# A change to a kernel

A Trainium2 kernel in raw Bass. Each change is traced through the code before it is run; then its result is given, and at the end why.

## The inputs

From the reference program:

~~~python
D_MODEL = 1024
BATCH = 1
SEQ = 512
DEPTH = 1
CHUNK = 64
Q_BLOCK = 128
HEAD_DIM = 64
H_FOX = 8
H_CHK = 8
W_FOX = H_FOX * HEAD_DIM
W_CHK = H_CHK * HEAD_DIM
LEFT_CHUNKS = 8
MAX_REL = 128
N_REL = 2 * MAX_REL + 1
N_BRANCH = 2
D_FF = 4 * D_MODEL
EPS = 1e-6
NEG = -1e30
N_IN = 3 * W_FOX + H_FOX + 3 * W_CHK + N_BRANCH * D_MODEL
SPLITS = tuple(np.cumsum([W_FOX, W_FOX, W_FOX, H_FOX, W_CHK, W_CHK, W_CHK]).tolist())
DEPTH_2 = 2
N_EVEN = (DEPTH_2 + 1) // 2
N_ODD = DEPTH_2 // 2
DN_ALPHA = (2.0 * DEPTH_2) ** 0.25
DN_BETA = (8.0 * DEPTH_2) ** -0.25
LN_EPS = 1e-5
RMS_EPS = 1e-6
GLA_HEADS = 4
GLA_DK = 64
GLA_DV = 128
GLA_GATE_RANK = 16
GLA_TAU = 16.0
GLA_QK = GLA_HEADS * GLA_DK
GLA_V = GLA_HEADS * GLA_DV
GLA_SPLITS = (GLA_QK, GLA_QK, GLA_V, GLA_V, GLA_GATE_RANK)
GLA_IN = sum(GLA_SPLITS)
GLA_OFFSETS = tuple(int(o) for o in np.cumsum(GLA_SPLITS)[:-1])
RW_HEADS = 8
RW_N = 64
RW_W = RW_HEADS * RW_N
RW_DECAY_RANK = 64
RW_A_RANK = 64
RW_GATE_RANK = 160
def setup_inputs(seed=0):
    out = dict(first_inputs(seed))
    for name, value in second_inputs(seed + 1).items():
        if name != "x":
            out[name + "_2"] = value
    return out
def setup_inputs(seed=0):
    import zlib
    import numpy as np
    out = dict(_drawn_inputs(seed))
    spreads = {}
    factors = {'norm1': 7.732,
     'norm2': 3.188,
     'gla_gate_b_2': 7.721,
     'gla_norm_g_2': 8.0,
     'rwkv_w2_2': 2.979,
     'rwkv_a0_2': 8.0,
     'rwkv_k_k_2': 8.0,
     'rwkv_k_a_2': 8.0,
     'rwkv_r_k_2': 3.261,
     'rwkv_ln_g_2': 8.0,
     'rwkv_ln_b_2': 8.0,
     'mla_q_norm_g_2': 8.0,
     'mla_w_q_b_2': 3.131,
     'mla_kv_norm_g_2': 8.0}
    for name, (base, spread) in spreads.items():
        noise = np.random.default_rng([zlib.crc32(name.encode()), seed]).standard_normal(out[name].shape)
        drawn = base * np.exp(spread * noise) if base else spread * noise
        out[name] = __import__('jax').numpy.asarray(drawn.astype(out[name].dtype))
    for name, factor in factors.items():
        out[name] = (out[name] * factor).astype(out[name].dtype)
    return out
~~~

## The kernel

This version passes the check below. Parts that the changes do not touch are left out, as marked.

~~~python
import math
from contextlib import ExitStack
import numpy as np
import concourse.bass as bass
from concourse import mybir
F32 = mybir.dt.float32
F32R = mybir.dt.float32r
BF16 = mybir.dt.bfloat16
I32 = mybir.dt.int32
ACT = mybir.ActivationFunctionType
ALU = mybir.AluOpType
AX = mybir.AxisListType
P = 128
T = 512
D = 1024
KD = D // P
# ... lines 17 to 28 left out
    def __init__(self, sem):
        self.sem, self.base = sem, 0
    def at(self, n):
        return self.sem, n + self.base
class Chain:
    def __init__(self, eng, signal, before=0):
        self.eng, self.counter, self.before, self.n = eng, signal, before, 0
# ... lines 36 to 40 left out
    def __init__(self, nc, ctx):
        self.nc, self.ctx, self.counters, self.stage_no, self.named = nc, ctx, {}, 0, 0
    def sb(self, ctx, name, shape, dtype=F32, side="left"):
        return ctx.enter_context(self.nc.sbuf_tensor(f"{name}_{self.stage_no}", shape, dtype, side=side))
    def alias(self, name, shape, dtype, at):
        return self.nc.alloc_sbuf_tensor_at(f"{name}_{self.stage_no}", shape, dtype, offset=at)
# ... lines 47 to 51 left out
    def sig(self, name):
        if name not in self.counters:
            self.counters[name] = Signal(self.ctx.enter_context(self.nc.semaphore(name)))
        return self.counters[name]
# ... lines 56 to 59 left out
def spread(ap, count, axis=1):
    shape = list(ap.shape)
    shape.insert(axis, count)
    return ap.unsqueeze(axis).broadcast_to(shape)
# ... lines 64 to 69 left out
    core.x = core.sb(ctx, "x", [P, KD, T])
    core.ident = core.sb(ctx, "ident", [P, P])
    core.ident16 = core.sb(ctx, "ident16", [P, P], BF16)
    core.ones = core.sb(ctx, "ones", [P, 32])
    core.mean_ones = core.sb(ctx, "mean_ones", [P, P])
    core.head_ones = core.sb(ctx, "head_ones", [P, P])
    core.centre = core.sb(ctx, "centre", [P, P])
    core.head_ident = core.sb(ctx, "head_ident", [P, HD])
    core.causal_mask = core.sb(ctx, "causal_mask", [P, P], BF16)
    core.chunk_mask = core.sb(ctx, "chunk_mask", [P, P], BF16)
    core.tri = core.sb(ctx, "tri", [P, 3, P])
    core.in_chunk = core.sb(ctx, "in_chunk", [P, CPT, HD])
    core.scan_keep = core.sb(ctx, "scan_keep", [P, T])
    core.pick_pair_head = core.sb(ctx, "pick_pair_head", [P, 4, P])
    core.of_own_half = core.sb(ctx, "of_own_half", [P, 2, HD])
# ... lines 85 to 92 left out
        for half in range(2):
            vectors += [(f"ln_g{layer}{half}", A["ln_g_2"][layer, half]),
                        (f"ln_b{layer}{half}", A["ln_b_2"][layer, half])]
    places, at = [], 0
    for name, src in vectors:
# ... lines 98 to 102 left out
    core.places, core.row_tiles = places, -(-at // P)
    core.vec = core.sb(ctx, "vec", [P, core.row_tiles * P])
    core.v = {name: core.vec[:, at:at + n] for name, _, at, n in places}
# ... lines 106 to 140 left out
    for n, src in enumerate((core.tri[:, 0, :], core.tri[:, 2, :])):
        chain.link(e.tensor_tensor(core.of_own_half[:, n, :], src[:, 0:HD], src[:, HD:P], ALU.add))
def activations(core, ctx):
    core.AH = core.sb(ctx, "act_hi", [P, KD, T], F32R)
    core.AL = core.sb(ctx, "act_lo", [P, KD, T], F32R)
class Span:
    def __init__(self, signal, n):
        self.sem, self.before = signal.sem, signal.base
        signal.base += n
# ... lines 150 to 157 stand in the diff
        assert n <= KD * P
    def raw_there(self):
        return [self.weights.landed_at(self.load)]
    def sources(self):
        return [(slice(0, self.n), self.weights.raw_of(self.load)[:, 0:self.n])]
class PairPart(Part):
    def __init__(self, weights, g, n, pair, which):
        super().__init__(weights, g, n, pair.loads[which in "cd"])
        self.pair, self.which = pair, which
    def raw_there(self):
        w, i = self.weights, self.pair.i
# ... lines 169 to 207 stand in the diff
        self.parts += pair.parts
        pair.loads[0].freed = [self.sums.at(4 * pair.i + 4), self.lo.at(pair.parts[0].g + 1)]
# ... lines 210 to 223 stand in the diff
            dst = self.raw_of(load)[:, first:first + load.kt * load.width].rearrange("p (k n) -> p k n", n=load.width)
# ... lines 225 to 231 stand in the diff
            self.load(e, i)
        self.issued = max(self.issued, n)
class Job:
    def __init__(self, weights, name, tiles, kt, pieces, group=1):
        self.name, self.tiles, self.kt, self.group = name, tiles, kt, group
        self.parts = [weights.add(kt, min(group, tiles - u), pieces(u)) for u in range(0, tiles, group)]
    def bind(self, operand, ready, epilogue):
        self.operand, self.ready, self.epilogue = operand, ready, epilogue
# ... lines 240 to 246 left out
    def factors(self, g, s, k):
        (w_hi, w_lo), at = g.split_of(self.part(s.u)), (s.u % self.group * self.kt + k) * P
        hi, lo = (x[:, s.cols] for x in self.operand(s, k))
        return (w_hi[:, at:at + P], hi), (w_hi[:, at:at + P], lo), (w_lo[:, at:at + P], hi)
class SevenJob(Job):
    def __init__(self, weights, name, tiles, kt, pieces):
        self.name, self.tiles, self.kt, self.group = name, tiles, kt, 1
        self.pairs = [weights.add_pair(kt, pieces(u), pieces(u + 1)) for u in range(0, tiles, 2)]
        self.parts = [part for pair in self.pairs for part in pair.parts]
    def bind_seven(self, seven):
        self.seven = seven
        for pair in self.pairs:
# ... lines 259 to 263 left out
class TokenJob(Job):
    def __init__(self, weights, name, kt, pieces, together=1):
        self.name, self.tiles, self.kt, self.group, self.together = name, NT, kt, NT, together
        self.parts = [weights.add(2, 1, pieces(k), T) for k in range(0, kt, 2)]
# ... lines 268 to 271 left out
    def factors(self, g, s, k):
        w_hi, w_lo = (w[:, k % 2 * T:k % 2 * T + T] for w in g.split_of(self.parts[k // 2]))
        hi, lo = (x[:, s.u * P:(s.u + 1) * P] for x in self.operand(s, k))
# ... lines 275 to 280 left out
EDGE = 4
class Sub:
    def __init__(self, job, u, cols, group=1):
        self.job, self.u, self.cols, self.group = job, u, cols, group
        self.pair = job.pairs[u // 2] if isinstance(job, SevenJob) else None
        self.starts = [job.starts(u, k) if cols.start == 0 else None for k in range(job.kt)]
        self.ends = [job.ends(u, k) if cols.stop == T else None for k in range(job.kt)]
class Gemm:
    BANKS, FEW = 6, 2
    def __init__(self, core, ctx, jobs, norms=(), first_parts=9, slots=5, few_banks=None, bank=None, given=0, few_first=None,
                 pair=None):
        self.core, self.ctx, self.weights, self.jobs, self.early = core, ctx, core.weights, jobs, first_parts
# ... lines 293 to 298 left out
        self.first, self.end = jobs[0].parts[0].g, jobs[-1].parts[-1].g + 1
        self.subs = []
# ... lines 301 to 321 left out
        self.bank = bank or [core.ps(ctx, f"acc{r}", [P, T]) for r in range(self.BANKS)]
        few, before = False, {}
        partial, made, made_act, acts, dves, found = 0, 0, 0, 0, 0, {}
        for n, s in enumerate(self.subs):
            few = (few or s.job is few_banks) and not (s.job is pair and s.u == 2)
            b = n % (self.FEW if few else States.ROOM if s.job is few_first else self.BANKS)
            s.n, s.acc, s.before = n, self.bank[b][:, s.cols], before.get(b)
            if s.pair is None:
                before[b] = lambda s=s: s.job.epilogue.emptied(self, s)
            elif s.group:
# ... lines 332 to 338 stand in the diff
                leader = s
            for k, part in enumerate(s.ends):
                if part:
                    part.ended_by, part.ended_in = n, None
                    if isinstance(s.job, TokenJob) and leader.group > 1 and k < s.job.kt - 1:
# ... lines 344 to 352 left out
            epilogue = s.job.epilogue
# ... lines 354 to 359 left out
        self.made, self.made_act = Span(core.sig("g_made_dve"), made), Span(core.sig("g_made_act"), made_act)
    def start_of(self, job):
        return next(s.n for s in self.subs if s.job is job)
    def last_sub(self, job, u):
        return [s for s in self.subs if s.job is job and s.u == u][-1]
    def sub_of(self, job, u, half):
        return next(s for s in self.subs if s.job is job and s.u == u and s.cols in (WHOLE, HALVES[half]))
    def act_of(self, s):
        return self.act.at(s.acts)
    def dve_of(self, s):
        return self.dve.at(s.dves)
    def dve_through(self, e, n):
        if n >= 0 and self.subs[n].dves:
# ... lines 373 to 379 stand in the diff
        return self.w_hi[slot], self.w_lo[slot]
    def freed_by(self, n):
        return [p for p, old in self.replaced() if old.ended_by == n and old.ended_in is None]
# ... lines 383 to 396 left out
    def split_high(self, e, part):
# ... lines 398 to 400 left out
        if part.g >= self.first + self.SLOTS:
            e.wait_ge(*w.used.at(part.g - self.SLOTS + 1))
        for at, src in part.sources():
            last = e.activation(self.split_of(part)[0][:, at], src, ACT.Copy)
        last.then_inc(w.hi.sem, 1)
    def split_low(self, e, part):
        w = self.weights
        e.wait_ge(*w.hi.at(part.g + 1))
        w_hi, w_lo = self.split_of(part)
        for at, src in part.sources():
            last = e.tensor_tensor(w_lo[:, at], src, w_hi[:, at].bitcast(F32), ALU.subtract)
        last.then_inc(w.lo.sem, 1)
    def multiply(self, e, group, between):
        w = self.weights
        kt = group[0].job.kt
        for k in range(kt):
            between(group[0].n + len(group) * k / kt, group[0].n + len(group) * (k + 1) / kt)
            for s in group:
                j, part = s.job, s.starts[k]
                if k == 0 and s.before:
                    e.wait_ge(*s.before())
# ... lines 422 to 424 left out
                first, second, third = j.factors(self, s, k)
# ... lines 426 to 428 left out
                if s.ends[k]:
                    last.then_inc(w.used.sem, 1)
                elif k == kt - 1:
                    last.then_inc(self.partial.sem, 1)
    def run(self, *hooks):
# ... lines 434 to 436 left out
        def _(e):
# ... lines 438 to 443 left out
        def _(e):
# ... lines 445 to 449 left out
        def _(e):
# ... lines 451 to 460 left out
        def _(e):
# ... lines 462 to 487 left out
        def _(e):
# ... lines 489 to 515 left out
class Hook:
# ... lines 517 to 529 left out
        return
    def gpsimd_first(self, e):
        return
# ... lines 533 to 539 stand in the diff
        name = core.name_of_next
        self.hi, self.lo = (core.alias(name(f"t_{s}"), [P, 4, 4, T // 2], F32R, at) for s, at in
                            (("hi", high_at), ("lo", low_at)))
# ... lines 543 to 557 stand in the diff
            e.wait_ge(*self.free)
        for k in range(4):
            if k == 0:
                e.wait_ge(*self.norm.lo_at(1, KD - 1))
                e.wait_ge(*self.norm.lo_at(1, KD - 2))
# ... lines 563 to 576 left out
        before = None
        s2, s1, s3, s4 = (self.S[:, n * T:(n + 1) * T] for n in range(4))
        for s in self.subs:
            pair, i = s.pair, s.pair.i
            (a11, a12), (a21, a22) = pair.blocks()
            if before:
                e.wait_ge(*w.sums.at(4 * i))
                e.wait_ge(*w.lo.at(before.parts[1].g + 1))
            else:
                e.wait_ge(*self.made.at(16))
            e.wait_ge(*w.landed_at(pair.loads[1]))
            e.tensor_tensor(s1, a21, a22, ALU.add).then_inc(w.sums.sem, 1)
            e.wait_ge(*w.landed_at(pair.loads[0]))
            e.wait_ge(*w.sums.at(4 * i + 1))
            e.tensor_tensor(s2, s1, a11, ALU.subtract).then_inc(w.sums.sem, 1)
            if before:
                e.wait_ge(*w.lo.at(before.parts[2].g + 1))
# ... lines 594 to 596 left out
            before = pair
    def halves(self, bank):
        return bank[:, 0:T // 2], bank[:, T // 2:T]
# ... lines 600 to 606 stand in the diff
            nonlocal step
            between(s.n + 2 * step / 7, s.n + 2 * (step + 1) / 7)
            step += 1
# ... lines 610 to 621 left out
        def room(n):
            if s.befores[n]:
                e.wait_ge(*s.befores[n]())
# ... lines 625 to 628 left out
        product(p1, a, 0, plain(0, first)).then_inc(w.made.sem, 1)
        room(1)
        product(p2, a, 1, plain(1, first)).then_inc(w.used.sem, 1)
        e.wait_ge(*w.lo.at(b.g + 1))
        product(p6, b, 0, sums(1)).then_inc(w.made.sem, 1)
        room(2)
# ... lines 635 to 652 stand in the diff
                g.split_high(e, part)
    def scalar_after(self, e, n):
        for k, after in enumerate(self.splits):
            if n == after:
                e.wait_ge(*self.made.at(4 * k + 4))
                if k == 0 and self.high_free:
                    e.wait_ge(*self.high_free)
                e.activation(self.hi[:, k, :, :], self.t[:, k, :, :], ACT.Copy).then_inc(self.t_hi.sem, 1)
# ... lines 661 to 689 stand in the diff
                e.wait_ge(*self.t_hi.at(k + 1))
                e.tensor_tensor(self.lo[:, k, :, :], self.t[:, k, :, :], self.hi[:, k, :, :].bitcast(F32),
                                ALU.subtract).then_inc(self.t_lo.sem, 1)
class Epilogue:
# ... lines 694 to 696 left out
    def emptied(self, g, s):
        return g.dve_of(s)
class Keep(Epilogue):
    DVE_TAKES = (0, 0)
    def __init__(self, dst, func=None, scale=1.0):
        self.dst, self.func, self.scale = dst, func or ACT.Copy, scale
    def there(self, g, s):
        return g.act_of(s)
    def emptied(self, g, s):
        return g.act_of(s)
    def scalar(self, e, g, s):
        e.wait_ge(*g.finished(s))
        e.activation(self.dst(s.u)[:, s.cols], s.acc, self.func, scale=self.scale).then_inc(g.act.sem, 1)
# ... lines 710 to 718 left out
class KeepShifted(Epilogue):
    def __init__(self, dst, share, shift, first=0):
        self.dst, self.share, self.shift, self.shifted = dst, share, shift, shift.shifted
        self.rest = shift.rest[:, first:first + share.shape[1]]
# ... lines 723 to 727 left out
    def vector(self, e, g, s):
        e.wait_ge(*g.act_of(s))
# ... lines 730 to 732 left out
class Shift(Hook):
    def __init__(self, core, ctx, shares, shifted):
        self.shares, self.shifted = shares, shifted
        self.rest = core.sb(ctx, "shift_rest", [P, sum(share.shape[1] for share in shares)])
        self.made = Span(core.sig("shift_made"), 1 + len(shares))
    def wait(self, e):
        e.wait_ge(*self.made.at(1 + len(self.shares)))
    def vector_after(self, e, n):
        if n == self.behind:
            e.memset(self.shifted[:, :, 0:1], 0.0).then_inc(self.made.sem, 1)
            at = 0
            for share in self.shares:
                rest = self.rest[:, at:at + share.shape[1]]
                e.tensor_scalar(rest, share, -1.0, 1.0, ALU.mult, ALU.add).then_inc(self.made.sem, 1)
# ... lines 747 to 749 left out
    def __init__(self, core, alpha=1.0, x_ready=always):
        self.x, self.alpha, self.x_ready = core.x, alpha, x_ready
# ... lines 752 to 759 left out
class ReluSquared(Epilogue):
    DVE_STEPS, ACT_STEPS = (1, 1), 1
    def __init__(self, r, y, high, low):
        self.r, self.y, self.high, self.low = r, y, high, low
    def emptied(self, g, s):
        return g.made_act.at(s.made_act)
    def scalar(self, e, g, s):
# ... lines 767 to 769 left out
        e.activation(r, s.acc, ACT.Relu).then_inc(g.made_act.sem, 1)
        e.wait_ge(*g.made_act.at(s.made_act))
        e.activation(self.high(s.u)[:, s.cols], r, ACT.Square).then_inc(g.act.sem, 1)
    def vector(self, e, g, s):
# ... lines 774 to 778 left out
        e.wait_ge(*g.act_of(s))
        e.tensor_tensor(self.low(s.u)[:, s.cols], y, self.high(s.u)[:, s.cols].bitcast(F32), ALU.subtract)\
         .then_inc(g.dve.sem, 1)
class SiluTimes(Epilogue):
    DVE_STEPS, DVE_TAKES = (0, 1), (0, 1)
    def __init__(self, gate, y, high, low):
# ... lines 785 to 796 stand in the diff
    def vector(self, e, g, s):
        if s.u % 2 == 0:
            return
        i = s.u // 2
        y = self.y[:, i % 2, s.cols]
# ... lines 802 to 808 stand in the diff
class GatedSum(Epilogue):
    DVE_STEPS, ACT_TAKES = (0, 2), (0, 1)
    def __init__(self, gates, y, high, low, gates_ready):
        self.gates, self.y, self.high, self.low, self.gates_ready = gates, y, high, low, gates_ready
    def emptied(self, g, s):
        return g.made.at(s.made - 1) if s.u % 2 else g.dve_of(s)
# ... lines 815 to 818 left out
    def vector(self, e, g, s):
        i = s.u // 2
        first, second, y = self.gates[:, i, :], self.gates[:, i + KD, :], self.y[:, i % 2, :]
# ... lines 822 to 824 left out
        if s.u % 2 == 0:
            e.tensor_tensor(first, first, s.acc, ALU.mult).then_inc(g.dve.sem, 1)
            return
        g.dve_through(e, s.n - 4)
        e.tensor_tensor(y, second, s.acc, ALU.mult).then_inc(g.made.sem, 1)
        e.wait_ge(*g.made.at(s.made - 1))
        e.wait_ge(*g.dve_of(s.partner))
        e.tensor_tensor(first, first, y, ALU.add).then_inc(g.made.sem, 1)
        e.wait_ge(*g.act_of(s))
        e.tensor_tensor(self.low(i), first, self.high(i).bitcast(F32), ALU.subtract).then_inc(g.dve.sem, 1)
class Lead(Hook):
    def __init__(self, core, src, high, low, after=(-1,) * KD):
        self.src, self.high, self.low, self.after = src, high, low, after
        self.hi, self.lo = Span(core.sig("lead_hi"), len(after)), Span(core.sig("lead_lo"), len(after))
    def scalar_after(self, e, n):
        for k, after in enumerate(self.after):
            if after == n:
                e.activation(self.high(k), self.src(k), ACT.Copy).then_inc(self.hi.sem, 1)
    def vector_after(self, e, n):
        for k, after in enumerate(self.after):
            if after == n:
                e.wait_ge(*self.hi.at(k + 1))
# ... lines 847 to 851 left out
    def __init__(self, core, tile, func, after):
        self.tile, self.func, self.after = tile, func, after
        self.done = Span(core.sig("through"), len(after))
    def scalar_after(self, e, n):
        for k, after in enumerate(self.after):
# ... lines 857 to 861 left out
    def __init__(self, k, cols, h, after, before):
        self.k, self.cols, self.h, self.after, self.before = k, cols, h, after, before
class Norm(Hook):
    RING, LATE_SQUARES = T * 4, False
    def __init__(self, core, src, n, squares, high=None, low=None, in_place=True, g=None, b=None, eps=0.0, features=D,
                 spans=HALVES, level=(-1, -1), root=(0, 0), scale=(-1, -1), ready=None, readers=(), lane=0, free=None, free_bank=None):
        self.core, self.src, self.n, self.high, self.low, self.in_place = core, src, n, high, low, in_place
# ... lines 869 to 871 left out
        self.readers, self.lane, self.free, self.free_bank = readers, lane, free, free_bank
        self.H = H = len(spans)
        self.width = spans[0].stop - spans[0].start
# ... lines 875 to 878 left out
        self.added = Span(core.sig("norm_added"), H * self.early)
        self.rooted, self.spread = Span(core.sig("norm_rooted"), H), Span(core.sig("norm_spread"), H)
        self.scaled = Span(core.sig("norm_scaled"), H * n)
        split, odd = high is not None, n // 2
        self.hi, self.lo = Span(core.sig("norm_hi"), split * H * n), Span(core.sig("norm_lo"), split * H * (n - odd))
# ... lines 884 to 903 left out
        bank, at = (self.core.stat_bank[h], T // 2) if self.H == 2 else (self.core.stat_bank[1], 0)
# ... lines 905 to 950 left out
        sums, level, at = self.sums_of(h), self.stat_of(h, 0), h * self.quarter
# ... lines 952 to 1017 left out
    def __init__(self, core, mean=(0, 0), centre=(-1, -1), **kinds):
        n = KD
        super().__init__(core, lambda k: core.x[:, k, :], n, **kinds)
        self.mean_before, self.centre_after = mean, centre
        self.totals = [EDGE - 1 + EDGE - 1, EDGE - 1 + 2 * (EDGE - 1)]
        self.totalled, self.placed = Span(core.sig("norm_total"), self.totals[1]), Span(core.sig("norm_placed"), 2 * n)
        self.meant, self.centred = Span(core.sig("norm_mean"), 2), Span(core.sig("norm_centred"), 2 * n)
# ... lines 1025 to 1085 left out
def norm_space(core, ctx, layer_norms=True, at=None, bank=None):
# ... lines 1087 to 1092 left out
    core.norm_squares = buffer("norm_squares", [P, Norm.RING])
    core.norm_stat = buffer("norm_stat", [P, 2, 3, P])
    if layer_norms:
        core.norm_total = buffer("norm_total", [P, T])
    else:
        core.norm_y = buffer("norm_y", [P, 4, T // 2])
    core.stat_bank = bank or [core.ps(ctx, f"norm_bank{n}", [P, T]) for n in range(2)]
def tile_of(x, at=0):
    return lambda k: x[:, at + k, :]
def operand_of(high, low, at=0):
    return lambda s, k: (high[:, at + k, :], low[:, at + k, :])
def behind(core, gemm, name, before, **kinds):
# ... lines 1105 to 1107 left out
    found = dict(ready=lambda k, h: before.epilogue.there(gemm, gemm.sub_of(before, k, h)), readers=(head, head + EDGE))
# ... lines 1109 to 1114 left out
    for h, first in enumerate((tail, tail + EDGE)):
# ... lines 1116 to 1123 left out
    return LayerNorm(core, squares=squares, mean=(a + 1.5, head + 0.5), centre=(a, b), level=(a + 1, b),
                     root=(a + 4.25, head + 3.25), scale=([(b - 1, 0, 4), (b, 4, KD)], b), **kinds)
# ... lines 1126 to 1407 left out
    def __init__(self, core, src, high, low, steps, free):
        self.src, self.high, self.low, self.steps, self.free = src, high, low, steps, free
        self.hi, self.lo = Span(core.sig("split_hi"), KD), Span(core.sig("split_lo"), KD)
# ... lines 1411 to 1431 left out
    def __init__(self, core, ctx, fa, scratch_at, forget_bias, qs, ks):
        H = 8
        self.H, self.core, self.fa, self.qs, self.ks, self.forget_bias = H, core, fa, qs, ks, forget_bias
        self.bias = core.sb(ctx, "forget_bias", [H, 1])
        self.z, self.mag, self.soft, self.log_f, self.cum, self.one = (
            core.alias(s, [H, T], F32, scratch_at + n * T * 4)
            for n, s in enumerate(("f_z", "f_abs", "f_soft", "f_log", "f_cum", "f_one")))
        self.loaded, self.row = Span(core.sig("f_loaded"), 16), Span(core.sig("f_row"), 16)
        self.steps = Span(core.sig("f_dve"), 5)
        self.exps, self.ones = Span(core.sig("f_act"), 2), Span(core.sig("f_ones"), 1)
# ... lines 1442 to 1480 left out
    def __init__(self, core, ctx, rel_bias, scratch, near, window):
        H = 8
        self.H, self.core, self.rel_bias, self.scratch, self.near, self.window = H, core, rel_bias, scratch, near, window
        self.ext, self.far = core.sb(ctx, "rel_extended", [H, EXTENDED]), core.sb(ctx, "rel_far", [P, H])
        self.loaded, self.extended = Span(core.sig("rel_loaded"), 16), Span(core.sig("rel_extended"), 1)
        self.stored, self.windows = Span(core.sig("rel_stored"), 16), Span(core.sig("rel_windows"), 32)
        self.made = Span(core.sig("rel_made"), 2)
# ... lines 1488 to 1511 left out
    def __init__(self, core, ctx, A, scratch_at, first):
        self.core, self.first, self.tiles = core, first, []
        self.positions, self.freq = A["positions_2"], A["rope_freq"]
        self.pos = core.alias("rope_pos", [P, T], I32, scratch_at)
        self.turns, self.over, self.angle, self.shifted = (
            core.alias(f"rope_{s}", [P, T], F32, scratch_at + (n + 1) * T * 4)
            for n, s in enumerate(("turns", "over", "angle", "shifted")))
        self.cosine, self.sine = (core.sb(ctx, f"rope_{s}", [P, T]) for s in ("cos", "sin"))
        self.rate, self.sign = core.sb(ctx, "rope_rate", [P, 1]), core.sb(ctx, "rope_sign", [P, 1])
        self.parity = core.alias("rope_parity", [P, HD], F32, scratch_at + 5 * T * 4)
        self.loaded, self.marked = Span(core.sig("rope_loaded"), 32), Span(core.sig("rope_marked"), 2)
        self.made, self.table = Span(core.sig("rope_made"), self.STEPS + 1), Span(core.sig("rope_table"), 2)
# ... lines 1524 to 1626 left out
    def __init__(self, rope, free):
        self.rope, self.free = rope, free
# ... lines 1629 to 1632 left out
    def __init__(self, rope):
        self.rope = rope
# ... lines 1635 to 1637 left out
    def __init__(self, signal, names):
        self.counter, self.names = signal, list(names)
        self.index = {name: n + 1 for n, name in enumerate(self.names)}
        assert len(self.index) == len(self.names)
        self.marked = 0
# ... lines 1643 to 1646 left out
    def at(self, name, it=0, ahead=0):
        return self.counter.at(it * len(self.names) + (ahead * len(self.names) + self.index[name]))
# ... lines 1649 to 1651 left out
    def __init__(self, signal, names):
        super().__init__(signal, len(names))
        self.index, self.marked = {name: n + 1 for n, name in enumerate(names)}, 0
# ... lines 1655 to 1935 left out
    def __init__(self, core, ctx, A, at):
        self.core, self.end = core, at + 3 * T * 4
        self.warm, self.warmed = core.sb(ctx, "rw_warm", [P, 1]), Span(core.sig("rwp_warmed"), 1)
        self.wa, self.g2 = (core.alias(s, [P, T], F32, at + n * T * 4) for n, s in enumerate(("rw_wa", "rw_g2")))
        self.g2_tail = core.alias("rw_g2_tail", [32, T], F32, at + 2 * T * 4)
        self.sources = A["rwkv_w2_2"][0], A["rwkv_a2_2"][0], A["rwkv_g2_2"][0]
        self.loaded = Span(core.sig("rwp_loaded"), 64)
# ... lines 1943 to 2741 left out
    def __init__(self, states, alpha):
        super().__init__(lambda u: states.early[:, u % 2, :], scale=1.0 / alpha)
        self.states = states
# ... lines 2745 to 2752 left out
def plan(core, A):
    w, jobs = core.weights, core.jobs
    w_in, fox = A["w_in"][0], 3 * 4 * P
    chk, gate = fox + 8, fox + 8 + 3 * 4 * P
# ... lines 2757 to 2786 left out
    odd = A["mla_w_in_2"][0]
# ... lines 2788 to 2790 left out
    for layer, mixed in enumerate(("even_w_out_2", "mla_w_out_2")):
# ... lines 2792 to 2798 left out
        for c, (first, n) in enumerate(CHUNKS):
            pieces = lambda u, first=first, up=up: columns(up, u % 2 * FFN2 + (first + u // 2) * P, KD)(0)
# ... lines 2801 to 2825 left out
def first_attentions(core, ctx, A, scratch, o, o_at, wide, wide_at):
# ... lines 2827 to 2871 left out
    first, second = g.start_of(J["chk_q"]), g.start_of(J["gates"])
# ... lines 2873 to 2879 left out
def mix_and_ffn(core, ctx, A, o, o_at, wide, wide_at):
# ... lines 2881 to 2885 left out
    tmp_at = nc.sbuf_base
# ... lines 2887 to 2910 left out
    gate = core.sb(ctx, "gla_gate", [P, NT, T])
# ... lines 2912 to 2970 left out
def even_out_to_end(core, ctx, A, o, o_at, out):
    J, nc, size = core.jobs, core.nc, T * 4
    act_at = nc.sbuf_base
    activations(core, ctx)
    norm_at = core.wide_at + KD * size
# ... lines 2976 to 2980 left out
    tmp_at = nc.sbuf_base
    tmp = [core.sb(ctx, f"tmp_{s}", [P, 2, T]) for s in "ry"]
    ffn = SwigluFfn(core, 0, tmp, hid_hi, hid_lo, ["mix0a", "mix0b"])
    wide = core.wide
    assert core.recurrent_at == hid_at
    decay, rate, gate, G_second = core.recurrent
# ... lines 2987 to 3000 left out
    odd = SwigluFfn(core, 1, tmp, hid_hi, hid_lo, ["mix1"], token_end=end)
    def normed(e, s, k):
        ffn.second_norm.wait(e, s, k)
    def x_placed(e, s, k):
        if s.u == 0:
            ffn.second_norm.wait_placed(e)
# ... lines 3007 to 3034 left out
    q_norm = Norm(core, tile_of(o), 6, [Square(k, WHOLE, 0, there[k], there[k] + 1.5) for k in range(6)],
                  tile_of(core.AH), tile_of(core.AL), g=core.v["q_g"], eps=1e-6, features=MLA_Q, spans=(WHOLE,),
                  level=(v0 - 1,), root=(v0 + 3,), scale=(v0 + 2,), readers=(g.start_of(J["qr0"]),), lane=1,
                  free=kv_norm.summed.at(2), free_bank=kv_norm.inverted.at(1),
                  ready=lambda k, h: J["q"].epilogue.there(g, g.sub_of(J["q"], k, 1)))
# ... lines 3040 to 3047 stand in the diff
    rope.add_again(k_pe[:, :], [(slice(HD, HD + ROPE), ks[HD:HD + ROPE, 1, h, :]) for h in range(4)])
    for quad in range(4):
        sub = g.last_sub(J[f"qr{quad}"], 0)
        rope.add(qr[:, quad % 2, :], swapped[:, quad % 2, :], g.act_of(sub), None if quad else sub.n + 1,
                 [(slice(32 * h, 32 * h + 32), qs[HD:HD + ROPE, quad % 2, h, :]) for h in range(4)])
    def ready(e, n):
        if n % 8 == 0:
            e.wait_ge(*g.act_of(g.last_sub(J[f"qn{n // 16}"], n // 8 % 2)))
        if n % 16 == 0:
            if n == 0:
                rope.wait(e, 0)
            elif n == 16:
                rope.wait_again(e)
            rope.wait(e, n // 16 + 1)
# ... lines 3062 to 3072 left out
        else:
            places += [span[0][0] + place for place in LAST_PLACES]
    mla = PairAttention(core, bank[2:8], places, of_quad(qs), of_quad(ks),
# ... lines 3076 to 3082 stand in the diff
    core.stage_no += 1
SPLIT_STEPS = (51, 52, 53, 54, 55, 57)
LAST_PLACES = [0.5, 0.7, 0.9] + [1.03 + 0.11 * n for n in range(13)]
def places_over(span, n, behind):
    total, found = sum(t for _, t in span) - behind, []
# ... lines 3088 to 3095 left out
class TokenResidual(Epilogue):
    ACT_TAKES = (0, 0)
    def __init__(self, token_end, half):
        self.token_end, self.half = token_end, half
    def scalar(self, e, g, s):
        return
    def vector(self, e, g, s):
        x = self.token_end.rows(s.u, self.half)
        e.wait_ge(*g.finished(s))
        e.wait_ge(*self.token_end.kept.at(2 * s.u + self.half + 1))
        e.tensor_tensor(x, x, s.acc, ALU.add).then_inc(g.dve.sem, 1)
class TokenEnd(Hook):
# ... lines 3108 to 3126 left out
    def gpsimd(self, e):
        e.wait_ge(*self.rows_free)
        for dst, src in zip((self.g_rows, self.b_rows), self.sources):
            e.dma_start(dst[:, :], src.partition_broadcast(P)).then_inc(self.loaded.sem, 16)
    def tensor(self, e, a, b):
        for n in range(2 * NT):
            if a <= self.turn_at + n < b:
                t, half = divmod(n, 2)
                if n == 0:
                    e.wait_ge(*self.g.dve_of(self.g.last_sub(self.before, KD - 1)))
# ... lines 3137 to 3187 left out
def first_block(core, A, scratch, o, o_at):
    with ExitStack() as c:
        activations(core, c)
        wide, wide_at = core.sb(core.free_wide, "wide", [P, 2 * KD, T], side="right"), core.nc.sbuf_top
# ... lines 3192 to 3211 left out
def transformer_program(nc, A, out):
    with ExitStack() as ctx:
# ... lines 3214 to 3218 left out
        o, o_at = core.sb(ctx, "o", [P, KD, T]), nc.sbuf_base - KD * T * 4
# ... lines 3220 to 3237 left out
~~~

## The check

Each version is built for the chip and then run in the instruction-level simulator with its race detector on. The run must end, and the outputs must be finite and agree with the reference within bounds. A version can fail by a data race, a semaphore race, a deadlock, NaN or inf, wrong values, a read of memory that it has not written, or a refusal by the build. The simulator fills memory that was never written with NaN and refuses most reads of bytes that still belong to an earlier tile.

## Change 1, to the kernel above

~~~diff
--- before.py
+++ after.py
@@ -150,8 +150,8 @@
     def at(self, n):
         return self.sem, n + self.before
 class Load:
-    def __init__(self, n, kt, pieces, width):
-        self.n, self.kt, self.pieces, self.width = n, kt, pieces, width
+    def __init__(self, n, kt, pieces, width, room):
+        self.n, self.kt, self.pieces, self.width, self.room = n, kt, pieces, width, room
 class Part:
     def __init__(self, weights, g, n, load):
         self.weights, self.g, self.n, self.load = weights, g, n, load
@@ -169,39 +169,44 @@
         first, second = (w.landed_at(load) for load in self.pair.loads)
         return {"a": [first], "b": [w.sums.at(4 * i + 2)], "c": [w.sums.at(4 * i + 4)], "d": [second]}[self.which]
     def sources(self):
-        first, second = (self.weights.raw_of(load) for load in self.pair.loads)
-        S = self.pair.seven.S
-        found = {"a": first[:, 0:2 * T], "b": S[:, 0:2 * T], "c": S[:, 2 * T:4 * T], "d": second[:, T:2 * T]}[self.which]
+        S, (_, (_, a22)) = self.pair.seven.S, self.pair.blocks()
+        found = {"a": self.weights.raw_of(self.pair.loads[0])[:, 0:2 * T], "b": S[:, 0:2 * T], "c": S[:, 2 * T:4 * T],
+                 "d": a22}[self.which]
         return [(slice(0, self.n), found)]
 class Pair:
     def __init__(self, weights, i, loads):
         self.weights, self.i, self.loads = weights, i, loads
     def blocks(self):
-        return [[self.weights.raw_of(load)[:, n * T:(n + 1) * T] for n in range(2)] for load in self.loads]
+        return [self.weights.halves_of(load, self.seven) for load in self.loads]
 class Weights:
     LOADS = 3
     def __init__(self, core, ctx):
         self.parts, self.loads, self.pairs = [], [], 0
-        self.arrivals, self.issued = [0] * self.LOADS, 0
+        self.arrivals, self.issued, self.singles, self.users = [0] * (self.LOADS + 1), 0, 0, {}
         self.raw = [core.sb(ctx, f"w32_{n}", [P, KD * P]) for n in range(self.LOADS)]
-        self.landed = [core.sig(f"w_landed{n}") for n in range(self.LOADS)]
+        self.landed = [core.sig(f"w_landed{n}") for n in range(self.LOADS + 1)]
         self.hi, self.lo, self.used = core.sig("w_hi_ready"), core.sig("w_lo_ready"), core.sig("w_used")
         self.sums, self.made = core.sig("w_sums"), core.sig("seven_made")
         self.kept, self.added = core.sig("seven_kept"), core.sig("seven_added")
-    def add_load(self, kt, pieces, width):
-        load = Load(len(self.loads), kt, pieces, width)
-        self.arrivals[load.n % self.LOADS] += 16 * len(pieces)
-        load.arrival = self.arrivals[load.n % self.LOADS]
+    def add_load(self, kt, pieces, width, room):
+        load = Load(len(self.loads), kt, pieces, width, room)
+        load.chunks = 2 if room == self.LOADS else 1
+        self.arrivals[room] += 16 * len(pieces) * load.chunks
+        load.arrival = self.arrivals[room]
+        load.before, self.users[room] = self.users.get(room), load
         self.loads.append(load)
         return load
     def add(self, kt, tiles, pieces, width=P):
-        load = self.add_load(kt, pieces, width)
+        load = self.add_load(kt, pieces, width, self.singles % self.LOADS)
+        self.singles += 1
         part = Part(self, len(self.parts), kt * tiles * width, load)
         load.freed = [self.lo.at(part.g + 1)]
         self.parts.append(part)
         return part
     def add_pair(self, kt, first, second):
-        pair = Pair(self, self.pairs, [self.add_load(kt, pieces, P) for pieces in (first, second)])
+        rooms = self.pairs % 2, self.LOADS - self.pairs % 2
+        pair = Pair(self, self.pairs, [self.add_load(kt, pieces, P, room) for pieces, room in zip((first, second), rooms)])
+        pair.loads[1].pair = pair
         self.pairs += 1
         pair.parts = [PairPart(self, len(self.parts) + n, T if which == "d" else 2 * T, pair, which)
                       for n, which in enumerate("abcd")]
@@ -210,14 +215,25 @@
         pair.loads[1].freed = [self.lo.at(pair.parts[3].g + 1)]
         return pair
     def raw_of(self, load):
-        return self.raw[load.n % self.LOADS]
+        return self.raw[load.room]
+    def halves_of(self, load, seven):
+        if load.room == self.LOADS:
+            return seven.extra
+        return [self.raw_of(load)[:, n * T:(n + 1) * T] for n in range(2)]
     def landed_at(self, load):
-        return self.landed[load.n % self.LOADS].sem, load.arrival
+        return self.landed[load.room].sem, load.arrival
     def load(self, e, n):
         load = self.loads[n]
-        if n >= self.LOADS:
-            for freed in self.loads[n - self.LOADS].freed:
+        if load.before:
+            for freed in load.before.freed:
                 e.wait_ge(*freed)
+        if load.chunks == 2:
+            for freed in load.pair.seven.extra_free if load.pair.seven.first_extra is load else ():
+                e.wait_ge(*freed)
+            (k0, kt, _, _, src), = load.pieces
+            for half, dst in enumerate(load.pair.seven.extra):
+                e.dma_start(dst.rearrange("p (k n) -> p k n", n=P), src[:, kt // 2 * half:kt // 2 * (half + 1), :])                 .then_inc(self.landed[load.room].sem, 16)
+            return
         for k0, kt, at, width, src in load.pieces:
             t, col = divmod(at, load.width)
             first = t * load.kt * load.width
@@ -225,7 +241,7 @@
             dst = dst[:, k0:k0 + kt, col:col + width]
             if src.shape[-1] < width:
                 dst = dst.rearrange("p k (h n) -> p (k h) n", n=src.shape[-1])
-            e.dma_start(dst, src).then_inc(self.landed[n % self.LOADS].sem, 16)
+            e.dma_start(dst, src).then_inc(self.landed[load.room].sem, 16)
     def loads_before(self, e, n):
         n = min(n, len(self.loads))
         for i in range(self.issued, n):
@@ -332,7 +348,7 @@
                 four = [(n + i) % self.BANKS for i in range(4)]
                 s.banks, s.befores = [self.bank[b] for b in four], [before.get(b) for b in four]
                 for i, b in enumerate(four):
-                    before[b] = lambda s=s, i=i: s.job.seven.emptied(s.pair.i, i)
+                    before[b] = (lambda s=s, i=i: s.job.seven.emptied(s.pair.i, i)) if i < 3 else                         (lambda s=s: s.job.epilogue.emptied(self, self.subs[s.n + 1]))
             found[s.job, s.u, s.cols.start, s.cols.stop] = s
             s.partner = found.get((s.job, s.u - 1, s.cols.start, s.cols.stop))
             if s.group:
@@ -373,7 +389,7 @@
             e.wait_ge(*self.dve.at(self.subs[n].dves))
     def finished(self, s):
         if s.pair:
-            return self.weights.added.at(4 * s.pair.i + 4)
+            return self.weights.added.at(5 * s.pair.i + (5 if s.u % 2 else 4))
         return self.weights.used.at(s.ends[-1].g + 1) if s.ends[-1] else self.partial.at(s.partial)
     def split_of(self, part):
         slot = (part.g - self.first) % self.SLOTS
@@ -533,7 +549,8 @@
     def gpsimd(self, e):
         return
 class SevenProducts(Hook):
-    def __init__(self, core, g, jobs, norm, high_at, low_at, sums_at, made_at, splits, free=None, high_free=None):
+    def __init__(self, core, g, jobs, norm, high_at, low_at, sums_at, made_at, extra, extra_free, splits, free=None,
+                 high_free=None):
         self.core, self.g, self.w, self.norm, self.splits, self.free = core, g, core.weights, norm, splits, free
         self.high_free = high_free
         self.subs = [s for s in g.subs if s.job in jobs and s.group]
@@ -543,15 +560,17 @@
         self.t = core.alias(name("t"), [P, 4, 4, T // 2], F32, low_at)
         self.S = core.alias(name("s"), [P, 4 * T], F32, sums_at)
         self.y = core.alias(name("t_y"), [P, 2, T], F32, sums_at)
-        self.z = core.alias(name("z"), [P, 7, T // 2], F32, made_at)
-        self.kept = core.alias(name("kept"), [P, T // 2], F32, made_at + 7 * T * 2)
+        self.z = core.alias(name("z"), [P, 5, T // 2], F32, made_at)
+        self.kept = core.alias(name("kept"), [P, T // 2], F32, made_at + 5 * T * 2)
+        self.extra = [core.alias(name("w32"), [P, T], F32, at)[:, :] for at in extra]
+        self.extra_free = extra_free
         self.whole, self.made = Span(core.sig("t_whole"), 8), Span(core.sig("t_made"), 16)
         self.t_hi, self.t_lo = Span(core.sig("t_hi"), 4), Span(core.sig("t_lo"), 4)
         for job in jobs:
             job.bind_seven(self)
+        self.first_extra = next(load for s in self.subs for load in s.pair.loads if load.room == self.w.LOADS)
         for s in self.subs:
-            for n in range(2):
-                g.subs[s.n + n].acc = self.z[:, 2 * n:2 * n + 2, :].rearrange("p h q -> p (h q)")
+            s.acc, g.subs[s.n + 1].acc = self.z[:, 0:2, :].rearrange("p h q -> p (h q)"), s.banks[3][:, :]
     def gpsimd(self, e):
         core, half, w = self.core, T // 2, self.w
         if self.free:
@@ -600,7 +619,7 @@
     def multiply(self, e, s, between):
         w, g, i, half = self.w, self.g, s.pair.i, T // 2
         a, b, c, d = s.pair.parts
-        (p1, _), (p2, p6), (p5, p7), (p3, p4) = (self.halves(bank) for bank in s.banks)
+        (p1, p3), (p2, p6), (p5, p7), (p4, _) = (self.halves(bank) for bank in s.banks)
         first, second = slice(0, half), slice(half, T)
         step = 0
         def product(acc, part, at, x):
@@ -635,18 +654,18 @@
         product(p5, b, 1, sums(0)).then_inc(w.used.sem, 1)
         e.wait_ge(*w.lo.at(c.g + 1))
         product(p7, c, 0, sums(2)).then_inc(w.made.sem, 1)
-        room(3)
         product(p3, c, 1, plain(1, second)).then_inc(w.used.sem, 1)
         e.wait_ge(*w.lo.at(d.g + 1))
+        room(3)
         product(p4, d, 0, sums(3)).then_inc(w.used.sem, 1)
     def emptied(self, i, n):
         w = self.w
-        return (w.kept.at(i + 1), w.added.at(4 * i + 1), w.added.at(4 * i + 3), w.added.at(4 * i + 4))[n]
+        return w.added.at(5 * i + (4, 1, 3)[n])
     def scalar_pair(self, e, s):
         w, i, g = self.w, s.pair.i, self.g
         e.wait_ge(*w.made.at(3 * i + 1))
         if i:
-            e.wait_ge(*w.added.at(4 * i - 3))
+            e.wait_ge(*w.added.at(5 * i - 4))
         e.activation(self.kept[:, :], self.halves(s.banks[0])[0], ACT.Copy).then_inc(w.kept.sem, 1)
         for old in s.carried + s.pair.parts[0:2]:
             for part in g.next_of(old):
@@ -661,29 +680,34 @@
     def vector_pair(self, e, s):
         w, i, g, z = self.w, s.pair.i, self.g, self.z
         a, b, c, d = s.pair.parts
-        _, p2_p6, p5_p7, p3_p4 = (bank[:, :].rearrange("p (h q) -> p h q", h=2) for bank in s.banks)
+        p2_p6, p5_p7 = (bank[:, :].rearrange("p (h q) -> p h q", h=2) for bank in s.banks[1:3])
+        (_, p3), _, (p5, _), (p4, rest) = (self.halves(bank) for bank in s.banks)
         if i:
-            e.wait_ge(*w.added.at(4 * i))
+            e.wait_ge(*w.added.at(5 * i))
         for sub in self.before_of(s):
             e.wait_ge(*sub.job.epilogue.emptied(g, sub))
         e.wait_ge(*w.made.at(3 * i + 2))
         e.wait_ge(*w.kept.at(i + 1))
-        e.tensor_tensor(z[:, 0:5:4, :], p2_p6, spread(self.kept[:, :], 2), ALU.add).then_inc(w.added.sem, 1)
+        e.tensor_tensor(z[:, 0:3:2, :], p2_p6, spread(self.kept[:, :], 2), ALU.add).then_inc(w.added.sem, 1)
         for old in s.carried + [a]:
             for part in g.next_of(old):
                 g.split_low(e, part)
         e.wait_ge(*w.made.at(3 * i + 3))
-        e.wait_ge(*w.added.at(4 * i + 1))
-        e.tensor_tensor(z[:, 5:7, :], p5_p7, spread(z[:, 4, :], 2), ALU.add).then_inc(w.added.sem, 1)
-        e.wait_ge(*w.added.at(4 * i + 2))
-        e.tensor_tensor(z[:, 3, :], p5_p7[:, 0, :], z[:, 6, :], ALU.add).then_inc(w.added.sem, 1)
+        e.wait_ge(*w.added.at(5 * i + 1))
+        e.tensor_tensor(z[:, 3:5, :], p5_p7, spread(z[:, 2, :], 2), ALU.add).then_inc(w.added.sem, 1)
+        e.wait_ge(*w.added.at(5 * i + 2))
+        if s.befores[3]:
+            e.wait_ge(*s.befores[3]())
+        e.tensor_tensor(rest, p5, z[:, 4, :], ALU.add).then_inc(w.added.sem, 1)
+        e.wait_ge(*w.used.at(c.g + 1))
+        e.tensor_tensor(z[:, 1, :], p3, z[:, 3, :], ALU.add).then_inc(w.added.sem, 1)
         for part in g.next_of(b):
             g.split_low(e, part)
         e.wait_ge(*w.used.at(d.g + 1))
-        e.tensor_tensor(z[:, 1:3, :], p3_p4, z[:, 5:7, :], ALU.add).then_inc(w.added.sem, 1)
+        e.tensor_tensor(p4, p4, z[:, 4, :], ALU.add).then_inc(w.added.sem, 1)
     def before_of(self, s):
         at = self.subs.index(s)
-        return [self.g.subs[self.subs[at - 1].n + n] for n in range(2)] if at else []
+        return [self.subs[at - 1]] if at else []
     def vector_after(self, e, n):
         for k, after in enumerate(self.splits):
             if n == after:
@@ -785,12 +809,14 @@
         self.gate, self.y, self.high, self.low = gate, y, high, low
     def emptied(self, g, s):
         return g.made.at(s.made) if s.u % 2 else g.act_of(s)
+    def gate_of(self, s):
+        return self.gate[:, 0 if s.pair else s.u // 2 % 2, s.cols]
     def scalar(self, e, g, s):
         i = s.u // 2
         if s.u % 2 == 0:
             e.wait_ge(*g.finished(s))
-            g.dve_through(e, s.n - 3)
-            e.activation(self.gate[:, i % 2, s.cols], s.acc, ACT.Silu).then_inc(g.act.sem, 1)
+            g.dve_through(e, s.n - 1 if s.pair else s.n - 3)
+            e.activation(self.gate_of(s), s.acc, ACT.Silu).then_inc(g.act.sem, 1)
         else:
             e.wait_ge(*g.made.at(s.made))
             e.activation(self.high(i)[:, s.cols], self.y[:, i % 2, s.cols], ACT.Copy).then_inc(g.act.sem, 1)
@@ -802,7 +828,7 @@
         e.wait_ge(*g.finished(s))
         e.wait_ge(*g.act_of(s.partner))
         g.dve_through(e, s.n - 4)
-        e.tensor_tensor(y, self.gate[:, i % 2, s.cols], s.acc, ALU.mult).then_inc(g.made.sem, 1)
+        e.tensor_tensor(y, self.gate_of(s), s.acc, ALU.mult).then_inc(g.made.sem, 1)
         e.wait_ge(*g.act_of(s))
         e.tensor_tensor(self.low(i)[:, s.cols], y, self.high(i)[:, s.cols].bitcast(F32), ALU.subtract)\
          .then_inc(g.dve.sem, 1)
@@ -3040,8 +3066,9 @@
     odd.norms(g, None)
     rope = Rope(core, ctx, A, values_at, g.start_of(J["up00"]) + 5)
     splits = [g.start_of(J["down00"]) + 3 + k for k in range(4)]
+    extra = norm_at + 14 * KD * P, tmp_at + size
     even_seven = SevenProducts(core, g, [J["up01"], J["up02"]], ffn.first_norm, core.wide_at, o_at, norm_at, norm_at + 8 * KD * P,
-                               splits, high_free=rope.table.at(2))
+                               extra, [ffn.first_norm.hi.at(2 * KD), g.act_of(g.last_sub(J["up00"], 10))], splits, high_free=rope.table.at(2))
     last_q = g.last_sub(J["q"], 5)
     rope.add(k_pe[:, :], swapped[:, 1, :], g.act_of(last_q), v0 + 3,
              [(slice(HD, HD + ROPE), ks[HD:HD + ROPE, 0, h, :]) for h in range(4)], scale)
@@ -3076,7 +3103,8 @@
                         lambda kt, head: v[:, kt, HD * head:HD * head + HD], tile_of(o), causal, ready, turn=3, split=split)
     split.attention = mla
     splits = [g.start_of(J["down10"]) + 2 + k for k in range(4)]
-    odd_seven = SevenProducts(core, g, [J["up11"]], odd.first_norm, core.wide_at, o_at, norm_at, norm_at + 8 * KD * P, splits)
+    odd_seven = SevenProducts(core, g, [J["up11"]], odd.first_norm, core.wide_at, o_at, norm_at, norm_at + 8 * KD * P,
+                              (norm_at + 14 * KD * P, tmp_at + size), [g.dve_of(g.last_sub(J["up10"], 11))], splits)
     g.late = range(g.start_of(J["v1"]), g.start_of(J["mix1"]))
     g.run(states, RopeLoad(rope, states.dve.of("lo3")), ffn.first_norm, even_seven, ffn.second_norm, kv_norm, RopeFirst(rope), q_norm, rope, mla,
           odd.first_norm, odd_seven, end)
~~~

### Trace

1. The diff, in order.
- `Load`, `add_load`: each load gets a `room`, `chunks`, `before`. Rooms 0 to 2 are `raw`, room 3 is new, with semaphore `w_landed3`.
- `PairPart.sources`, `blocks`, `halves_of`: block views of a pair's second load come from `raw` or `seven.extra`.
- `add`, `add_pair`: singles rotate over three rooms. Pairs take rooms (0,3) or (1,2).
- `Weights.load`: waits on `load.before.freed`, then on `extra_free` for the first extra load, and uses two DMAs for room 3.
- `before[b]`, `finished`, `emptied`: `added` goes from 4 to 5 per pair. Bank 3 is freed by the odd sub's epilogue.
- `SevenProducts`: `z` goes from 7 to 5 slabs, `kept` moves, and there are two `extra` tiles. Even accumulators are in `z`, odd ones in bank 3.
- `multiply`: p3 moves to bank 0's second half and p4 to bank 3's first half. `room(3)` moves later.
- `vector_pair`: five adds, two of them writing PSUM bank 3.
- `SiluTimes`: pair subs use gate slab 0 only, with a `dve_through` of `n - 1`.
- Two call sites pass `extra` and `extra_free`.

2. Room bytes. `S` takes 4*512*4 = 8192 bytes at `norm_at`, which is `8 * KD * P`. `z` takes 5*1024 = 5120 at `norm_at + 8192`. `kept` takes 1024 at `made_at + 5 * T * 2`, ending at norm_at + 14336. `extra[0]` starts at `14 * KD * P` = 14336 and takes 2048, ending at 16384. The old end was 8192 + 7168 + 1024 = 16384. No overlap and no growth.

3. Arrival counts. A room 3 load adds `16 * len(pieces) * 2`. `(k0, kt, _, _, src), = load.pieces` demands one piece, so this is 32, and the loop issues two DMAs of 16 each. The halves are k 0 to 3 and 4 to 7, each 4*128 = 512 columns, matching `[P, T]`. Two DMAs share one semaphore, but consumers wait for the full total and the next load in that room waits for `freed`. This closes.

4. Could an in-order load queue lock? Pair 0 uses rooms 0 and 3, pair 1 rooms 1 and 2, pair 2 rooms 0 and 3. No printed wait points forward. The blocks' names are fixed by `pair.seven`, already used as `self.pair.seven.S`.

5. The sums. Add 1: z[0] = p2 + p1 and z[2] = p6 + p1. Add 2: z[3] = p5 + z[2], z[4] = p7 + z[2]. Add 3: rest = p5 + z[4]. Add 4: z[1] = p3 + z[3]. Add 5: p4 = p4 + z[4]. Old: z[5] = p5 + z4 and z[6] = p7 + z4, z[3] = p5 + z[6], z[1] = p3 + z[5], z[2] = p4 + z[6]. The even accumulator was z[0], z[1] and is still so. The odd one was z[2], z[3] and is now (p4, rest) in bank 3, same order. Values agree. `finished` gives 5i + 4 for the even sub and 5i + 5 for the odd, matching adds 4 and 5. Each add has only one PSUM input, and the F32 writes to PSUM are legal.

6. Reuse of `z`. Next pair's add 1 waits `added.at(5 * i)` and the previous even sub's `emptied`, an act count for the Silu that read z[0:2]. The odd accumulator is no longer in `z`, so `before_of` returning one sub is enough. Bank 3 is released to its next user by `emptied` of `subs[s.n + 1]`, and its own previous user's release, `s.befores[3]`, is taken both before add 3 and in `room(3)`.

7. Is add 3's write into bank 3 ordered against p4's matmuls into bank 3? Add 3 waits `made` 3i + 3 (p7). The tensor queue goes from p7 to p3, then `lo.at(d.g + 1)` and `room(3)`, then p4. `room(3)` concerns the previous user. The `lo` of d is produced either in the loop `for old in s.carried + [a]`, printed before add 3, or earlier. No printed wait makes p4 follow add 3. They write disjoint halves of the same bank and quadrants. The Trainium skill on PSUM says two engines in one bank and quadrant at once raise an error, disjoint columns included. P3 stands between them and usually gives vector time, so this is a possible collision rather than a certain one.

8. Bank 0 likewise: scalar copies p1 into `kept` after `made` 3i + 1, while p3 is written later to the same bank. Products p2, p6, p5 and p7 stand between. Whether `lo` of c follows `kept` depends on slot counts and `carried`, whose lines are left out. No finding here.

9. Now `extra[1]` at `tmp_at + size`. `tmp` is two tensors `[P, 2, T]` from `tmp_at`: `tmp_r` takes 4096 bytes, so `tmp_at + 2048` is `tmp_r[:, 1, :]`. With `tmp` given to `SwigluFfn`, that is the gate's slab 1, provided r is the gate; its constructor is left out, but `gate_of` fixing slab 0 for pair subs matches exactly this use.

10. Who still uses slab 1 before the seven jobs? `up00` is the plain job before `up01`. For it `gate_of` gives slab `s.u // 2 % 2`. Trips: u = 0 and 1 use slab 0, u = 2 and 3 slab 1, u = 8 and 9 slab 0, u = 10 and 11 (i = 5) slab 1. At u = 10 scalar writes `e.activation(self.gate_of(s), s.acc, ACT.Silu).then_inc(g.act.sem, 1)`. At u = 11 vector reads it: after `g.finished(s)` and `g.act_of(s.partner)`, `e.tensor_tensor(y, self.gate_of(s), s.acc, ALU.mult)`.

11. The even side's release is `[ffn.first_norm.hi.at(2 * KD), g.act_of(g.last_sub(J["up00"], 10))]`. The second entry is the same count that admits the u = 11 read. It says slab 1 has been written, not that it has been read. The odd side asks `g.dve_of(g.last_sub(J["up10"], 11))`, which comes after the read, since that increment is on the subtraction that follows `made` and `act_of`.

12. Might another wait cover the read? The first extra load has no `before`. Ahead of it in the list is pair 0's first load in room 0, whose `before` is a single ahead of it in the list; its release is `lo.at(part.g + 1)`. The split of even `up00`'s last part must precede u = 11's matmuls, because they need `w_lo`, and so it precedes the gate read. `first_norm.hi` precedes `up00`'s own later products. Neither of these two follows the read. The pacing of the load-issuing block in `run` is left out; whether the release of that `before` follows the read, the printed lines do not show.

13. Timing. Silu for u = 10 completes; the issuing queue may at once start the DMA that writes 2048 bytes per partition over slab 1. Vector still needs u = 11's matmuls: 8 k tiles times three products over 512 columns, about 24 * 216 ns, near 5 us. A DMA of this size has a fixed cost near 2 us, so the overwrite can land before the read, giving weights in place of Silu values.

14. Within the seven jobs the gate slab 0 is guarded: scalar waits `dve_through(e, s.n - 1)`, the previous pair's odd sub, whose dve count follows its read. For the first pair, s.n - 1 is `up00`'s u = 11, also safe. The later extra loads wait for `before.freed`, `lo` of d; the s1 sum also reads a21 and a22, but d's c neighbour and `sums` precede that split by vector's part order and gpsimd's s3, s4 chain as before.

15. Weighing. Arithmetic, sizes and counts agree. The first fault is the even side's first extra load: its DMA write to gate slab 1 is ordered only after the slab's write by scalar, not after vector's read at u = 11. It comes before any seven product is complete. The bank 3 overlap of step 7 is second and is of the same class. The forecast is a data race on SBUF, with wrong values only as its consequence.

Verdict before the run: it fails with a data race (chance of passing: 10 in 100).

### Result

The version failed with a data race.

~~~text
PsumBankConflict: PSUM bank conflict (core 0): PE WRITE(bank2_3) and the earlier Activation READ(bank2_3) both use PSUM bank 2, partitions 0-31, and nothing orders them: the earlier instruction is Activation instruction #807 and engine PE is only synchronized with Activation instructions through #805.
Prior Instruction I-20660 : ACT Activation wait:S[seven_made]>=1 out=[dt.float32@seven_kept_7_3_11740_set:[[256, 128], [1, 256]]] in=[dt.float32@bank2_3_set:[[512, 128], [1, 256]], 0, 1, 0] func=ActivationFunctionType.Copy  update:S[seven_kept]++1
Current Instruction I-14251 :  PE Matmult out=[dt.float32@bank2_3_set+256:[[512, 128], [1, 256]]] in=[dt.float32r@act_hi_3_set+2304:[[4096, 128], [1, 256]], dt.float32r@w_hi0_3_set+512:[[1024, 128], [1, 128]]] start_tensor_calc=True stop_tensor_calc=False tile_size=(128, 128) tile_position=(0, 0) 
~~~

## Trying a fix

The earlier access, Activation #807, waits for `seven_made>=1` and reads columns 0 to 255 of `bank2_3` into `kept`: p1. The PE write at `+256` is p3, which the change moved into bank 0's second half. PE knows Activation only through #805. Step 8 of the trace left this pair open: p2, p6, p5 and p7 stand between, but none waits for `w.kept`. Columns differ; bank and quadrant do not. PE must wait for `w.kept.at(i + 1)` before p3. The same slip is in bank 3 (step 7): add 3 writes `rest` after p7 while p4 may be running. Add 3 must follow `w.used.at(d.g + 1)`. Holding vector there, rather than PE, adds no wait to p4, and vector waits for that count later anyway.

~~~diff
--- before.py
+++ after.py
@@ -655,4 +655,5 @@
         e.wait_ge(*w.lo.at(c.g + 1))
         product(p7, c, 0, sums(2)).then_inc(w.made.sem, 1)
+        e.wait_ge(*w.kept.at(i + 1))
         product(p3, c, 1, plain(1, second)).then_inc(w.used.sem, 1)
         e.wait_ge(*w.lo.at(d.g + 1))
@@ -699,4 +700,5 @@
         if s.befores[3]:
             e.wait_ge(*s.befores[3]())
+        e.wait_ge(*w.used.at(d.g + 1))
         e.tensor_tensor(rest, p5, z[:, 4, :], ALU.add).then_inc(w.added.sem, 1)
         e.wait_ge(*w.used.at(c.g + 1))
~~~

p3 now follows the scalar read, and add 3 follows p4, so both shared banks are ordered. No count or space changes. The copy into `kept` needs only p1 and earlier work, and p4 needs neither add 3 nor add 4, so no cycle is visible. The gate slab release of steps 9 to 13 stays: `down00` likely lies between, and its later `lo` counts likely order the read. That and left-out lines are the remaining risk; a pass is likelier than not. Chance of passing: 77 in 100.

The patched version passed the check.

The run confirms the `kept` wait: the reported conflict is gone. The wait for `w.used.at(d.g + 1)` before add 3 was not run alone, so no run shows that it was needed; the printed lines of step 7 do. The patched version was not run on a chip. The patch cures both shared banks. It gives up the overlap of p4 with adds 3 and 4 and the `g.next_of(b)` splits. That the later `lo` counts of `down00` order the gate read is a guess at left-out lines.

## Why change 1 failed

In the kernel before the change the other half of bank 0 was unused, and the bank's next user waited `w.kept.at(i + 1)` through `emptied`. That wait protected the copy only from a later user of the bank, so a second product of the same pair in the bank needs its own.

The rule, from the message and the Trainium skill on PSUM, is that between two engines order is owed per bank and quadrant, disjoint columns included. On a chip the two raise `PSUM_COLLISION` if they overlap in time. Four products stand between, so an overlap is possible, not certain (not run).

The trace in hindsight. The trace reached the outcome by a wrong cause: steps 9 to 13 put the gate slab first. Step 8 named the reported pair and closed it with "No finding here", leaning on left-out lines.
Step 15, "The first fault is the even side's first extra load", is false: the message names a PSUM bank. Its forecast of "a data race on SBUF" is false too. Step 12 rested on left-out issuing code. Step 14's "`s.n - 1` is `up00`'s u = 11" is false, whatever the quoting of its names: `splits` has the operands of the first pair split at subs of `down00`, so that job stands between `up00` and the first pair. The patched version keeps that `extra_free` and passed the detector, so the claimed race was not reported there.
Step 7 holds: no printed wait put p4 after add 3. The failing run stopped before showing it; the patched version does not have that fault, because add 3 now waits for `w.used.at(d.g + 1)`. Step 9's gate as `tmp_r` was a guess.

To carry over. When a change moves an engine's output into a PSUM bank, find for each other engine's read or write of the same quadrants of that bank a wait, or a chain of waits, that orders it against the new write, on either engine's queue. Disjoint columns do not help, and intervening products are not an order.
